# A change to a kernel

A Trainium2 kernel in Tile for eight cores. Each change is traced through the code before it is run; then its result is given, and at the end why.

## The inputs

From the reference program:

~~~python
D_MODEL = 1024
BATCH = 1
SEQ = 1024
DEPTH = 2
HEAD_DIM = 64
EPS = 1e-6
SWA_Q_HEADS = 8
SWA_KV_HEADS = 2
SWA_GROUP = SWA_Q_HEADS // SWA_KV_HEADS
WINDOW = 128
BLOCK = 128
SWA_WIDTH = SWA_Q_HEADS * HEAD_DIM
KV_WIDTH = SWA_KV_HEADS * HEAD_DIM
SSM_WIDTH = D_MODEL // 2
SSM_GROUP_CH = 16
SSM_GROUPS = SSM_WIDTH // SSM_GROUP_CH
SSM_STATE = 64
DT_MIN = 0.001
DT_MAX = 0.1
EVEN_IN = SWA_WIDTH + 2 * KV_WIDTH + SSM_WIDTH
EVEN_MIX = SWA_WIDTH + SSM_WIDTH
SB_HEADS = D_MODEL // HEAD_DIM
SB_WIDTH = SB_HEADS * HEAD_DIM
SB_BLOCK = 128
D_FF = -(-8 * D_MODEL // (3 * 256)) * 256
N_EVEN = (DEPTH + 1) // 2
N_ODD = DEPTH // 2
kernel_name = "hybrid_swa_s5_stickbreaking_trunk"
~~~

The reference program's inputs, by name, type and shape, before any split over the cores:

~~~text
x: bfloat16 [1, 1024, 1024]
even_norm: bfloat16 [1, 1024]
even_w_in: bfloat16 [1, 1024, 1280]
q_norm: bfloat16 [1, 64]
k_norm: bfloat16 [1, 64]
sinks: bfloat16 [1, 8]
ssm_a_re: bfloat16 [1, 32, 64]
ssm_a_im: bfloat16 [1, 32, 64]
ssm_b_re: bfloat16 [1, 32, 64, 16]
ssm_b_im: bfloat16 [1, 32, 64, 16]
ssm_c_re: bfloat16 [1, 32, 16, 64]
ssm_c_im: bfloat16 [1, 32, 16, 64]
ssm_d: bfloat16 [1, 512]
ssm_log_dt: bfloat16 [1, 32]
ssm_w_glu: bfloat16 [1, 512, 512]
ssm_b_glu: bfloat16 [1, 512]
even_w_out: bfloat16 [1, 1024, 1024]
odd_norm: bfloat16 [1, 1024]
odd_w_in: bfloat16 [1, 1024, 3072]
odd_w_out: bfloat16 [1, 1024, 1024]
ffn_norm: bfloat16 [2, 1024]
ffn_w_gate: bfloat16 [2, 1024, 2816]
ffn_w_up: bfloat16 [2, 1024, 2816]
ffn_w_down: bfloat16 [2, 2816, 1024]
~~~

## The kernel

This version passes the check below. Parts that the changes do not touch are left out, as marked.

~~~python
import concourse.bass as bass
import concourse.tile as tile
from concourse import mybir
from concourse.replica_groups import get_cc_xor_peer_info
F32, BF16, I32 = mybir.dt.float32, mybir.dt.bfloat16, mybir.dt.int32
AF = mybir.ActivationFunctionType
ALU = mybir.AluOpType
AX = mybir.AxisListType
ET = mybir.EngineType
GROUPS = [list(range(8))]
P = 128
D = 1024
KB = 8
DFF = 2816
EPS = 1e-6
TWO_PI = 6.283185
RND = 12582912.0
DBG = None
def input_shard_spec():
    c8 = ("core_a", "core_b", "hbm")
    return {
        "x": (None, c8, None),
# ... lines 23 to 32 left out
def kernel(tc, ins, outs):
    nc = tc.nc
    out = outs[0]
    V, S, G, T = nc.vector, nc.scalar, nc.gpsimd, nc.tensor
    def dbg(name, ap):
        if DBG is not None:
            DBG(nc, name, ap)
    with (
        tc.sbuf_pool(name="const", bufs=1) as const,
        tc.sbuf_pool(name="wgu", bufs=4) as wgu,
        tc.sbuf_pool(name="wdn", bufs=3) as wdn,
        tc.sbuf_pool(name="keep", bufs=1) as keep,
    ):
        psum = tc.psum_pool(name="ps", bufs=8)
        ps = psum.__enter__()
        pid = nc.sync.partition_id()
        def bank(name):
            return ps.tile([P, 512], F32, name=name, tag="b")
        def bank16(name):
            return ps.tile([P, 1024], BF16, name=name, tag="b")
        history = []
        def load(dst, src, after=()):
            d = nc.sync.dma_start(out=dst, in_=src)
            for x in (*history[-3:-2], *after):
                if x is not None:
                    tc.add_manual_dep(d.ins, x.ins.name, mybir.DependencyInfo(mybir.DependencyClass.Sync, mybir.DependencyReason.DATA))
            history.append(d)
        def ffn_tiles(l):
            wgv = ins["ffn_w_gate"][l].rearrange("(k p) n -> p k n", p=P)
            wuv = ins["ffn_w_up"][l].rearrange("(k p) n -> p k n", p=P)
            wdv = ins["ffn_w_down"][l].rearrange("(k p) n -> p k n", p=P)
            gu, dn, todo = [], [], []
            for j in range(6):
                w = 512 if j < 5 else 256
                t = wgu.tile([P, 2, KB, 512], BF16, name=f"gu{l}_{j}", tag="gu")
                for i, src in enumerate((wgv, wuv)):
                    for kh in range(2):
                        todo.append((t[:, i, 4 * kh : 4 * kh + 4, 0:w], src[:, 4 * kh : 4 * kh + 4, 512 * j : 512 * j + w]))
                gu.append(t)
                pool = wdn if l == 0 or j < 3 else wdx
                t = pool.tile([P, 4, D], BF16, name=f"dn{l}_{j}", tag="dn")
                for kh in range(0, w // P, 2):
                    todo.append((t[:, kh : kh + 2, :], wdv[:, 4 * j + kh : 4 * j + kh + 2, :]))
                dn.append(t)
            return gu, dn, todo
        ph1 = tc.sbuf_pool(name="ph1", bufs=1)
        p1 = ph1.__enter__()
        wg = p1.tile([P, 4, 512], BF16, name="wg")
        wo = p1.tile([P, 8, D], BF16, name="wo")
        gu0, dn0, todo0 = ffn_tiles(0)
        mix0 = tc.sbuf_pool(name="mix0", bufs=1)
        m0 = mix0.__enter__()
        f32t = lambda nm, shp, tag=None: m0.tile(shp, F32, name=nm, tag=tag or nm)
        b16t = lambda nm, shp, tag=None: m0.tile(shp, BF16, name=nm, tag=tag or nm)
# ... lines 87 to 92 left out
        yr = keep.tile([P, 512], BF16, name="yr")
        orr = keep.tile([P, 512], BF16, name="orr")
        ro = keep.tile([P, 8, P], BF16, name="ro")
        xo = keep.tile([P, D], BF16, name="xo")
        prj = tc.sbuf_pool(name="prj", bufs=1)
        mp = prj.__enter__()
        win = mp.tile([P, KB, 1280], BF16, name="win")
        xh = mp.tile([P, KB, P], BF16, name="xh")
        xl = mp.tile([P, KB, P], BF16, name="xl")
        order = tc.manual_schedule(engines={ET.PE, ET.Activation, ET.DVE, ET.Pool, ET.SP})
        order.__enter__()
        bc = lambda ap, shape: ap.to_broadcast(shape)
        rows_a = b16t("rows_a", [P, P])
        c_in = b16t("c_in", [48, 4, 64])
# ... lines 107 to 114 left out
        rows_n = const.tile([24, P], BF16, name="rows_n")
# ... lines 116 to 120 left out
        wv = ins["even_w_in"][0].rearrange("(k p) n -> p k n", p=P)
        dma = nc.sync.dma_start
        first = [
            lambda: dma(out=rows_a[32:34, :], in_=ins["ssm_a_re"][0].rearrange("(j g) n -> j (g n)", g=2)),
            lambda: dma(out=rows_a[64:66, :], in_=ins["ssm_a_im"][0].rearrange("(j g) n -> j (g n)", g=2)),
            lambda: dma(out=d_in[:], in_=ins["ssm_d"][0].rearrange("(g p) -> g p", p=16)),
            lambda: dma(out=c_in[0:16], in_=ins["ssm_c_re"][0].rearrange("g p n -> p g n")),
            lambda: dma(out=c_in[32:48], in_=ins["ssm_c_im"][0].rearrange("g p n -> p g n")),
            lambda: dma(out=b_re[:], in_=ins["ssm_b_re"][0].rearrange("(j g) n p -> (g n) j p", g=2)),
            lambda: dma(out=b_im[:], in_=ins["ssm_b_im"][0].rearrange("(j g) n p -> (g n) j p", g=2)),
        ]
        dma(out=xo[:], in_=ins["x"][0])
        S.dma_start(out=rows_g[:], in_=ins["even_norm"][0].rearrange("(k p) -> k p", p=P))
        S.dma_start(out=dt_in[:], in_=ins["ssm_log_dt"][0].rearrange("(j g) -> j g", g=2))
        for k in range(KB):
            dma(out=win[:, k, :], in_=wv[:, k, :])
            if k < len(first):
                first[k]()
        dma(out=gq[:], in_=ins["q_norm"][:, :].to_broadcast([P, 64]))
# ... lines 140 to 144 left out
        for _ in range(3):
            load(*todo0.pop(0))
        ident = const.tile([P, P], BF16, name="ident")
        G.memset(ident[:], 1.0)
        G.affine_select(out=ident[:], in_=ident[:], pattern=[[-1, P]], compare_op=ALU.is_equal, fill=0.0, base=0, channel_multiplier=1)
        m05 = const.tile([P, 10], F32, name="m05")
        V.memset(m05[:], -0.5)
        halfpi = const.tile([P, 1], F32, name="halfpi")
        V.memset(halfpi[:], TWO_PI / 4)
        cnt_i = m0.tile([P, 145], I32, name="cnt_i")
# ... lines 155 to 158 left out
        G.tensor_copy(out=cnt[:], in_=cnt_i[:])
        mask = b16t("mask", [P, 2, 256])
        NEG = -1e30
        G.memset(mask[:], 0.0)
        G.memset(mask[:, 1, 0:P], NEG)
        G.affine_select(out=mask[:, 0, 0:P], in_=mask[:, 0, 0:P], pattern=[[1, P]], compare_op=ALU.is_gt, fill=NEG, base=0, channel_multiplier=-1)
# ... lines 165 to 171 left out
        V.memset(h[:], 0.0)
        def rsqrt(v, y, t, ss, scale, filler=()):
            filler = list(filler)
            def fill():
                if filler:
                    filler.pop(0)()
            V.tensor_scalar(out=v, in0=ss, scalar1=scale, scalar2=EPS, op0=ALU.mult, op1=ALU.add)
            fill()
            V.tensor_scalar(out=y.bitcast(I32), in0=v.bitcast(I32), scalar1=-0.5, scalar2=1597463007.0, op0=ALU.mult, op1=ALU.add)
            fill()
            for _ in range(2):
                V.tensor_tensor(out=t, in0=y, in1=y, op=ALU.mult)
                fill()
                V.scalar_tensor_tensor(out=t, in0=t, scalar=-0.5, in1=v, op0=ALU.mult, op1=ALU.mult)
                fill()
                V.scalar_tensor_tensor(out=y, in0=t, scalar=1.5, in1=y, op0=ALU.add, op1=ALU.mult)
                fill()
            for f in filler:
                f()
        def rpow(out, ss, n, count):
            G.tensor_scalar(out=out, in0=ss, scalar1=count * EPS, scalar2=None, op0=ALU.add)
            G.tensor_tensor(out=out, in0=out, in1=m05[:, 0:n], op=ALU.pow)
# ... lines 194 to 197 left out
        G.tensor_scalar(out=rx[:], in0=rx[:], scalar1=32.0, scalar2=None, op0=ALU.mult)
# ... lines 199 to 203 left out
        V.tensor_copy(out=rows_a[0:2, :].rearrange("j (g n) -> j g n", g=2), in_=bc(dt_in[:].unsqueeze(2), [2, 2, 64]))
        V.tensor_copy(out=gev[:], in_=gp_[:, 0:8])
        def x_split(hf, ks_):
            for k in ks_:
                V.scalar_tensor_tensor(out=xl[:, k, :], in0=tpx[:, k * P : k * P + P], scalar=gev[:, k : k + 1], in1=xh[:, k, :], op0=ALU.mult, op1=ALU.subtract)
        def x_high(hf):
            V.tensor_tensor(out=xh[:, 4 * hf : 4 * hf + 4, :], in0=tpx[:, 512 * hf : 512 * hf + 512].rearrange("p (k t) -> p k t", k=4), in1=bc(gev[:, 4 * hf : 4 * hf + 4].unsqueeze(2), [P, 4, P]), op=ALU.mult)
        pu_, pk_, pq_ = bank("pu_"), bank("pk_"), bank("pq_")
        def project(k):
            st, sp = k == 0, k == KB - 1
            T.matmul(pk_[:, 0:256], lhsT=xh[:, k, :], rhs=win[:, k, 512:768], start=st, stop=False)
            T.matmul(pu_[:], lhsT=xh[:, k, :], rhs=win[:, k, 768:1280], start=st, stop=sp)
            T.matmul(pq_[:], lhsT=xh[:, k, :], rhs=win[:, k, 0:512], start=st, stop=False)
            T.matmul(pk_[:, 0:P], lhsT=xl[:, k, :], rhs=win[:, k, 512:640], start=False, stop=sp)
            T.matmul(pq_[:], lhsT=xl[:, k, :], rhs=win[:, k, 0:512], start=False, stop=sp)
# ... lines 219 to 221 left out
        V.tensor_copy(out=rows_a[96:100, :].rearrange("g (s p) -> g s p", s=8), in_=bc(d_in[:].unsqueeze(1), [4, 8, 16]))
# ... lines 223 to 229 left out
        V.tensor_copy(out=smv[:], in_=smp[:, 0:P])
# ... lines 231 to 235 left out
        G.tensor_tensor(out=fr[:], in0=ai, in1=dt_[:], op=ALU.mult)
        G.tensor_scalar(out=fr[:], in0=fr[:], scalar1=0.15915494309189535, scalar2=None, op0=ALU.mult)
        G.tensor_tensor(out=ex[:], in0=ar, in1=dt_[:], op=ALU.mult)
        NT_ = 145
# ... lines 240 to 250 left out
        G.tensor_tensor(out=gqk[:], in0=gq[:], in1=gk[:], op=ALU.mult)
        G.tensor_scalar(out=gqk[:], in0=gqk[:], scalar1=0.125, scalar2=None, op0=ALU.mult)
        V.tensor_scalar(out=r1[:], in0=tt[:], scalar1=RND, scalar2=-RND, op0=ALU.add, op1=ALU.add)
        V.tensor_tensor(out=tt[:], in0=tt[:], in1=r1[:], op=ALU.subtract)
        V.tensor_scalar(out=r1[:], in0=tt[:], scalar1=0.25, scalar2=RND, op0=ALU.add, op1=ALU.add)
        V.scalar_tensor_tensor(out=r1[:], in0=r1[:], scalar=-RND, in1=tt[:], op0=ALU.add, op1=ALU.subtract)
# ... lines 257 to 259 left out
        warm = f32t("warm", [P, 1])
        S.activation(warm[:], m05[:, 0:1], AF.Exp)
        den, t2, lm1, wr, wi = [f32t(n, [P, 2]) for n in ("den", "t2", "lm1", "wr", "wi")]
        V.tensor_tensor(out=den[:], in0=ar, in1=ar, op=ALU.mult)
        V.tensor_tensor(out=t2[:], in0=ai, in1=ai, op=ALU.mult)
        V.tensor_tensor(out=den[:], in0=den[:], in1=t2[:], op=ALU.add)
        V.reciprocal(out=den[:], in_=den[:])
# ... lines 267 to 275 left out
        V.tensor_copy(out=c_re[:], in_=cpv[:, :, 0:16])
        V.tensor_copy(out=c_im[:], in_=cpv[:, :, 32:48])
        lr, li = f32t("lr", [P, 2, 17]), f32t("li", [P, 2, 17])
        V.tensor_tensor(out=li[:], in0=mg[:], in1=sn[:, :, 0:17], op=ALU.mult)
        V.tensor_tensor(out=lr[:], in0=mg[:], in1=cs[:, :, 0:17], op=ALU.mult)
# ... lines 281 to 284 left out
        G.tensor_scalar(out=cni[:], in0=c_im[:], scalar1=-1.0, scalar2=None, op0=ALU.mult)
# ... lines 286 to 288 left out
        V.tensor_tensor(out=wb[:], in0=l1i, in1=ai, op=ALU.mult)
        V.tensor_tensor(out=wi[:], in0=l1i, in1=ar, op=ALU.mult)
        V.tensor_scalar(out=lm1[:], in0=l1r, scalar1=-1.0, scalar2=None, op0=ALU.add)
        V.tensor_tensor(out=wr[:], in0=lm1[:], in1=ar, op=ALU.mult)
        V.tensor_tensor(out=wa[:], in0=lm1[:], in1=ai, op=ALU.mult)
        V.tensor_tensor(out=wr[:], in0=wr[:], in1=wb[:], op=ALU.add)
        V.tensor_tensor(out=wi[:], in0=wi[:], in1=wa[:], op=ALU.subtract)
        V.tensor_tensor(out=wr[:], in0=wr[:], in1=den[:], op=ALU.mult)
        V.tensor_tensor(out=wi[:], in0=wi[:], in1=den[:], op=ALU.mult)
        def cmul(nm, xr, xi, yr, yi, shp, eng, outr, outi, conj=None):
            a, b, c, d = [m0.tile(shp, F32, name=nm + e, tag=f"cm{e}_{shp[1]}_{eng is G}")[:] for e in "abcd"]
            step = lambda o, p, q, op: (lambda: eng.tensor_tensor(out=o, in0=p, in1=q, op=op))
            return [
                step(a, xr, yr, ALU.mult), step(b, xi, yi, ALU.mult), step(c, xr, yi if conj is None else conj, ALU.mult),
                step(outr, a, b, ALU.subtract), step(d, xi, yr, ALU.mult), step(outi, c, d, ALU.add if conj is None else ALU.subtract),
            ]
# ... lines 305 to 334 left out
        ks = b16t("ks", [P, 2, 2, 2, 64])
# ... lines 336 to 342 left out
        S.copy(out=qs[:, :, 0, :], in_=pqv)
        for f in wrev[0]:
            f()
        V.tensor_reduce(out=sks[:], in_=sqk[:], axis=AX.X, op=ALU.add)
        rsqrt(fv[:], fk[:], ft[:], sks[:], 1.0 / 64, filler=wrev[1])
        V.tensor_scalar(out=fk[:], in0=fk[:], scalar1=rx[:], scalar2=None, op0=ALU.mult)
# ... lines 349 to 352 left out
        V.tensor_tensor(out=qs[:, :, 1, :], in0=pqv, in1=qs[:, :, 0, :], op=ALU.subtract)
        for d2 in range(2):
            V.tensor_tensor(out=ks[:, :, 1, d2, :], in0=kn[:], in1=ks[:, :, 0, 0, :], op=ALU.subtract)
        V.tensor_reduce(out=sqs[:], in_=sq[:], axis=AX.X, op=ALU.add)
        cc0 = tc.collective(replica_groups=GROUPS, shared_outs=[ur[:], vb[:], qkr[:], nfq[:]], sems=2)
        cc = cc0.__enter__()
        sem_u, sem_q = cc.sems
        inc = cc.remote_dma_broadcast_einops(ur[:], usd[:], remote_sem=sem_u, rearrange="R (c s) S f -> S (R c) s f", sizes={"c": 16, "s": 8})
        inc += cc.remote_dma_broadcast_einops(vb[:], vsd[:].rearrange("p a b d -> p (a b) d"), remote_sem=sem_u, rearrange="R p S f -> S p R f")
        cc.wait_inc(sem_u, inc, acquire=[ur[:], vb[:]])
        trig_u = cc.last_trigger
        for _ in range(3):
# ... lines 365 to 375 left out
        S.copy(out=v2[:].rearrange("p a b -> p (a b)"), in_=v2p[:, 0:512])
        S.copy(out=uc[:], in_=ur[:].rearrange("p s (g q) -> p g s q", g=4))
# ... lines 378 to 382 left out
        G.tensor_scalar(out=fqd[:, :, 0], in0=fqd[:, :, 0], scalar1=rx[:], scalar2=-8.0, op0=ALU.mult, op1=ALU.mult)
        V.tensor_copy(out=qksd[:, :, 0:P], in_=qtp[:].rearrange("p (s t) -> p s t", s=8))
        S.copy(out=kts[:].rearrange("p a b -> p (a b)"), in_=ktp[:, 0:512])
        V.tensor_copy(out=qksd[:, :, P:].rearrange("p (a b) f -> p a b f", a=2), in_=bc(kts[:].unsqueeze(2), [P, 2, 4, 256]))
        inc = cc.remote_dma_broadcast_einops(qkr[:], qksd[:], remote_sem=sem_q, rearrange="R p S f -> S p R f")
        inc += cc.remote_dma_broadcast_einops(nfq[:], fqd[:], remote_sem=sem_q, rearrange="R p S f -> S p R f")
        cc.wait_inc(sem_q, inc, acquire=[qkr[:], nfq[:]])
        trig_q = cc.last_trigger
        cc0.__exit__(None, None, None)
# ... lines 392 to 398 left out
        f32a = lambda nm, shp, tag=None: ma.tile(shp, F32, name=nm, tag=tag or nm)
        b16a = lambda nm, shp, tag=None: ma.tile(shp, BF16, name=nm, tag=tag or nm)
# ... lines 401 to 406 left out
        S.copy(out=u[:].rearrange("p a b -> p (a b)"), in_=up[:, 0:512])
# ... lines 408 to 421 left out
        for g2 in range(2):
            S.copy(out=m1[:].rearrange("p (j g) t -> p g j t", g=2)[:, g2], in_=m1p[g2][:, 0:256].rearrange("p (j t) -> p j t", j=2))
        ct, st = cs[:, :, 17:145], sn[:, :, 17:145]
        xpv = xp[:].rearrange("p (r j c) -> p r j c", r=2, j=2)
        z = f32a("z", [P, 2, 2, P])
        za, zb, zc, zd = [f32a(n, [P, 2, P]) for n in ("za", "zb", "zc", "zd")]
        V.tensor_tensor(out=za[:], in0=xpv[:, 0], in1=ct, op=ALU.mult)
        V.tensor_tensor(out=zb[:], in0=xpv[:, 1], in1=st, op=ALU.mult)
        V.tensor_tensor(out=zc[:], in0=xpv[:, 1], in1=ct, op=ALU.mult)
        V.tensor_tensor(out=zd[:], in0=xpv[:, 0], in1=st, op=ALU.mult)
        V.tensor_tensor(out=z[:, 0], in0=za[:], in1=zb[:], op=ALU.add)
        V.tensor_tensor(out=z[:, 1], in0=zc[:], in1=zd[:], op=ALU.subtract)
        gs = f32a("gs", [P, 2, 2, P])
        V.tensor_tensor_scan(out=gs[:].rearrange("p a b c -> p (a b c)"), data0=m8[:].rearrange("p a c -> p (a c)"), data1=z[:].rearrange("p a b c -> p (a b c)"), initial=0.0, op0=ALU.mult, op1=ALU.add)
        nsnk = f32a("nsnk", [P, 1])
        fq = f32a("fq", [P, 8])
        G.tensor_scalar(out=nsnk[:], in0=snk[:], scalar1=-1.0, scalar2=None, op0=ALU.mult)
        G.tensor_scalar(out=fq[:], in0=nfq[:, :, 0], scalar1=-1.0, scalar2=None, op0=ALU.mult)
# ... lines 440 to 442 left out
        def scores(i):
            scs[i] = bank(f"sc{i}")
            for n in (2 * i, 2 * i + 1):
                o = scs[i][:, 256 * (n % 2) : 256 * (n % 2) + 256]
                T.matmul(o, lhsT=ident[:], rhs=mask[:, 1 if n == 0 else 0, :], start=True, stop=False)
                k0 = max(n - 1, 0)
                for e in range(2):
                    T.matmul(o[:, 256 - (n + 1 - k0) * P :], lhsT=qkr[:, n, 0:P], rhs=qkr[:, k0 : n + 1, P + e * P : 2 * P + e * P], start=False, stop=(e == 1))
        def rowmax(i):
            m = mx[:, 2 * i : 2 * i + 2]
            V.reduce_max(out=m, in_=scs[i][:].rearrange("p (n k) -> p n k", n=2), axis=AX.X)
            V.tensor_tensor(out=m, in0=m, in1=nfq[:, 2 * i : 2 * i + 2, 0], op=ALU.mult)
            V.tensor_scalar(out=m, in0=m, scalar1=nsnk[:], scalar2=None, op0=ALU.min)
        def exps(i):
            for n in (2 * i, 2 * i + 1):
                S.activation(pr[:, n, :], scs[i][:, 256 * (n % 2) : 256 * (n % 2) + 256], AF.Exp, scale=fq[:, n : n + 1], bias=mx[:, n : n + 1], accum_out=rs[:, n : n + 1])
        def denom(hf):
            h4 = slice(4 * hf, 4 * hf + 4)
            V.tensor_tensor(out=rs[:, h4], in0=rs[:, h4], in1=es[:, h4], op=ALU.add)
            V.tensor_scalar(out=rs[:, h4], in0=rs[:, h4], scalar1=0.25, scalar2=None, op0=ALU.mult)
            V.reciprocal(out=rs[:, h4], in_=rs[:, h4])
        ptps, ptts, opp = {}, {}, {}
        def pflip(i):
            ptps[i] = bank16(f"ptp{i}")
            ptts[i] = b16a(f"pt{i}", [P, 4, P])
            for n2 in range(2):
                for b in range(2):
                    T.transpose(ptps[i][:, (2 * n2 + b) * P : (2 * n2 + b + 1) * P], pr[:, 2 * i + n2, b * P : b * P + P], ident[:])
        def pcopy(i, eng):
            eng(out=ptts[i][:].rearrange("p a b -> p (a b)"), in_=ptps[i][:, 0:512])
        def pv(i):
            if i % 2 == 0:
                opp[i // 2] = bank(f"op{i // 2}")
            for n in (2 * i, 2 * i + 1):
                o = opp[i // 2][:, (n % 4) * 64 : (n % 4) * 64 + 64]
                if n > 0:
                    T.matmul(o, lhsT=ptts[i][:, 2 * (n % 2), :], rhs=vb[:, n - 1, :], start=True, stop=False)
                T.matmul(o, lhsT=ptts[i][:, 2 * (n % 2) + 1, :], rhs=vb[:, n, :], start=(n == 0), stop=True)
        def oout(hf):
            h4 = slice(4 * hf, 4 * hf + 4)
            V.tensor_tensor(out=osb[:, h4, :], in0=opp[hf][:, 0:256].rearrange("p (n d) -> p n d", n=4), in1=bc(rs[:, h4].unsqueeze(2), [P, 4, 64]), op=ALU.mult)
        scores(0)
        V.tensor_tensor(out=za[:], in0=gs[:, 0], in1=ct, op=ALU.mult)
        G.tensor_tensor(out=zc[:], in0=gs[:, 1], in1=ct, op=ALU.mult)
        V.tensor_tensor(out=zb[:], in0=gs[:, 1], in1=st, op=ALU.mult)
        V.tensor_tensor(out=zd[:], in0=gs[:, 0], in1=st, op=ALU.mult)
        V.tensor_tensor(out=h[:, 0, :, 1 : P + 1], in0=za[:], in1=zb[:], op=ALU.subtract)
        V.tensor_tensor(out=h[:, 1, :, 1 : P + 1], in0=zc[:], in1=zd[:], op=ALU.add)
        rowmax(0)
        scores(1)
        yp = [bank("yp0"), bank("yp1")]
        for j in range(2):
            for g2 in range(2):
                T.matmul(yp[g2][:, j * P : j * P + P], lhsT=u[:, 2 * j + g2, :], rhs=m1[:, 2 * j + g2, :], start=True, stop=False)
                T.matmul(yp[g2][:, j * P : j * P + P], lhsT=u[:, 2 * j + g2, :], rhs=dmat[:, 2 * j + g2, :], start=False, stop=False)
            for ri, m in enumerate((m3r, m3i)):
                for g2 in range(2):
                    r0 = 64 * g2
# ... lines 501 to 506 left out
        for g2 in range(2):
            S.activation(y2[:, g2, :], yp[g2][:, 0:256], AF.Square)
        V.tensor_scalar(out=y2[:], in0=y2[:], scalar1=0.044715, scalar2=1.0, op0=ALU.mult, op1=ALU.add)
        for g2 in range(2):
            V.tensor_tensor(out=y2[:, g2, :], in0=y2[:, g2, :], in1=yp[g2][:, 0:256], op=ALU.mult)
# ... lines 512 to 517 left out
        for g2 in range(2):
            for j in range(2):
                V.scalar_tensor_tensor(out=ysb[:, :, 32 * j + 16 * g2 : 32 * j + 16 * g2 + 16], in0=yt[:, g2, P * j : P * j + P].rearrange("p (t q) -> p t q", t=8), scalar=1.0, in1=yp[g2][:, P * j : P * j + P].rearrange("p (t q) -> p t q", t=8), op0=ALU.add, op1=ALU.mult)
        cc1 = tc.collective(replica_groups=GROUPS, shared_outs=[yr[:], orr[:]], sems=2)
        cc = cc1.__enter__()
        inc = cc.remote_dma_broadcast_einops(yr[:].rearrange("p (r f) -> p r f", r=8), ysb[:], remote_sem=cc.sems[0], rearrange="R (S c) s f -> S (c s) R f", sizes={"c": 16, "s": 8})
        cc.wait_inc(cc.sems[0], inc, acquire=[yr[:]])
        trig_y = cc.last_trigger
        rowmax(3)
        exps(3)
# ... lines 528 to 536 left out
        pflip(3)
        pcopy(3, S.copy)
        oout(0)
        pv(2)
        pv(3)
        denom(1)
        oout(1)
        inc = cc.remote_dma_broadcast_einops(orr[:].rearrange("p (r f) -> p r f", r=8), osb[:], remote_sem=cc.sems[1], rearrange="R p S f -> S p R f")
        cc.wait_inc(cc.sems[1], inc, acquire=[orr[:]])
        trig = cc.last_trigger
        cc1.__exit__(None, None, None)
        dbg("ysb", ysb[:])
        dbg("osb", osb[:])
        def all_to_all(dst, src):
            with tc.collective(replica_groups=GROUPS, shared_outs=[dst], sems=1) as cc:
                inc = cc.remote_dma_broadcast_einops(dst, src, remote_sem=cc.sems[0], rearrange="R p S f -> S p R f")
                cc.wait_inc(cc.sems[0], inc, acquire=[dst])
                return cc.last_trigger
        for _ in range(2):
            load(*todo0.pop(0), after=[trig_y])
        for t in todo0:
            load(*t, after=[trig])
        def flip4(nm, src):
            tp = bank16(nm + "p")
            dst = p1.tile([P, 4, P], BF16, name=nm)
            for k in range(4):
                T.transpose(tp[:, k * P : k * P + P], src[:, k * P : k * P + P], ident[:])
            S.copy(out=dst[:, 0:2].rearrange("p a b -> p (a b)"), in_=tp[:, 0:256])
            V.tensor_copy(out=dst[:, 2:4].rearrange("p a b -> p (a b)"), in_=tp[:, 256:512])
            return dst
        gp = bank("gp")
        T.matmul(gp[:], lhsT=ones1[:], rhs=bglu[:], start=True, stop=False)
        yT = flip4("yT", yr)
        for k in range(4):
            T.matmul(gp[:], lhsT=yT[:, k, :], rhs=wg[:, k, :], start=False, stop=(k == 3))
        th = p1.tile([P, 512], BF16, name="th")
        yg = p1.tile([P, 512], BF16, name="yg")
        for hf in range(2):
            c = slice(256 * hf, 256 * hf + 256)
            S.activation(th[:, c], gp[:, c], AF.Tanh, scale=0.25)
            V.scalar_tensor_tensor(out=yg[:, c], in0=th[:, c], scalar=1.0, in1=yr[:, c], op0=ALU.add, op1=ALU.mult)
        ygT = flip4("ygT", yg)
        xpy = [bank(f"xpy{hf}") for hf in range(2)]
        xpo = [bank(f"xpo{hf}") for hf in range(2)]
        for k in range(4):
            for hf in range(2):
                T.matmul(xpy[hf][:], lhsT=ygT[:, k, :], rhs=wo[:, 4 + k, hf * 512 : hf * 512 + 512], start=(k == 0), stop=(k == 3))
        x1 = keep.tile([P, D], F32, name="x1", tag="xa")
        x1b = keep.tile([P, D], BF16, name="x1b", tag="xb")
        oT = flip4("oT", orr)
        for hf in range(2):
            V.scalar_tensor_tensor(out=x1[:, hf * 512 : hf * 512 + 512], in0=xpy[hf][:], scalar=0.25, in1=xo[:, hf * 512 : hf * 512 + 512], op0=ALU.mult, op1=ALU.add)
        for hf in range(2):
            for k in range(4):
                T.matmul(xpo[hf][:], lhsT=oT[:, k, :], rhs=wo[:, k, hf * 512 : hf * 512 + 512], start=(k == 0), stop=(k == 3))
        for hf in range(2):
            V.scalar_tensor_tensor(out=x1b[:, hf * 512 : hf * 512 + 512], in0=xpo[hf][:], scalar=0.25, in1=x1[:, hf * 512 : hf * 512 + 512], op0=ALU.mult, op1=ALU.add)
        rnp = bank16("rnp")
        T.transpose(rnp[:, 0:24], rows_n[:], ident[0:24, 0:24])
        gn = const.tile([P, 24], F32, name="gn")
        S.copy(out=gn[:], in_=rnp[:, 0:24])
        g_ffn, g_odd = [gn[:, 0:8], gn[:, 8:16]], gn[:, 16:24]
        order.__exit__(None, None, None)
        att.__exit__(None, None, None)
        mix0.__exit__(None, None, None)
        ph1.__exit__(None, None, None)
        wdx_ = tc.sbuf_pool(name="wdx", bufs=3)
        wdx = wdx_.__enter__()
        ph2 = tc.sbuf_pool(name="ph2", bufs=1)
        p2 = ph2.__enter__()
        wo1 = p2.tile([P, 8, D], BF16, name="wo1")
        wq = p2.tile([P, KB, 384], BF16, name="wq")
        wqv = ins["odd_w_in"][0].rearrange("(k p) n -> p k n", p=P)
        wo1v = ins["odd_w_out"][0].rearrange("(r p) n -> p r n", p=P)
        for i in range(3):
            load(wq[:, :, i * P : i * P + P], wqv[:, :, bass.ds(i * D + pid * P, P)])
        def norm_t(pool, nm, xr, gain):
            jk = pool.tile([P, D], BF16, name=nm + "jk")
            s1 = pool.tile([P, 2], F32, name=nm + "s1")
            for hf in range(2):
                S.activation(jk[:, hf * 512 : hf * 512 + 512], xr[:, hf * 512 : hf * 512 + 512], AF.Square, accum_out=s1[:, hf : hf + 1])
            s2 = pool.tile([P, 1], F32, name=nm + "s2")
            G.tensor_tensor(out=s2[:], in0=s1[:, 0:1], in1=s1[:, 1:2], op=ALU.add)
            r = pool.tile([P, 1], F32, name=nm + "r")
            rpow(r[:], s2[:], 1, D)
            hn = pool.tile([P, D], BF16, name=nm + "hn")
            ht = [pool.tile([P, 2, P], BF16, name=nm + f"ht{i}") for i in range(4)]
            for i in range(4):
                V.tensor_scalar(out=hn[:, i * 256 : i * 256 + 256], in0=xr[:, i * 256 : i * 256 + 256], scalar1=r[:], scalar2=32.0, op0=ALU.mult, op1=ALU.mult)
                tp = bank16(nm + f"tp{i}")
                for k in range(2):
                    T.transpose(tp[:, k * P : k * P + P], hn[:, (2 * i + k) * P : (2 * i + k + 1) * P], ident[:])
                V.tensor_tensor(out=ht[i][:], in0=tp[:, 0:256].rearrange("p (k t) -> p k t", k=2), in1=bc(gain[:, 2 * i : 2 * i + 2].unsqueeze(2), [P, 2, P]), op=ALU.mult)
            return ht
        def ffn(l, xr, xb, gu, dn, cols, finish):
            with tc.sbuf_pool(name=f"ffn{l}", bufs=2) as fp:
                ht = []
                for i in range(2):
                    tp = bank16(f"xt{l}_{i}")
                    t = fp.tile([P, 4, P], BF16, name=f"ht{l}_{i}")
                    for k in range(4):
                        T.transpose(tp[:, k * P : k * P + P], xb[:, (4 * i + k) * P : (4 * i + k + 1) * P], ident[:])
                    for k in range(2):
                        S.activation(t[:, k, :], tp[:, k * P : k * P + P], AF.Copy, scale=g_ffn[l][:, 4 * i + k : 4 * i + k + 1])
                    V.tensor_tensor(out=t[:, 2:4, :], in0=tp[:, 256:512].rearrange("p (k t) -> p k t", k=2), in1=g_ffn[l][:, 4 * i + 2 : 4 * i + 4].unsqueeze(2).to_broadcast([P, 2, P]), op=ALU.mult)
                    ht.append(t)
                jk = fp.tile([P, D], BF16, name=f"jk{l}")
                rr = fp.tile([P, 1], F32, name=f"rr{l}")
                S.activation(jk[:], xr[:], AF.Square, accum_out=rr[:])
                rpow(rr[:], rr[:], 1, D)
                G.tensor_scalar(out=rr[:], in0=rr[:], scalar1=32.0, scalar2=None, op0=ALU.mult)
                acc = [bank(f"acc{l}_{i}") for i in range(len(cols))]
                hh, hT = {}, {}
                def up(j, between):
                    w = 512 if j < 5 else 256
                    pg, pu = bank(f"pg{l}_{j}"), bank(f"pu{l}_{j}")
                    for i, pp in enumerate((pg, pu)):
                        for k in range(KB):
                            T.matmul(pp[:, 0:w], lhsT=ht[k // 4][:, k % 4, :], rhs=gu[j][:, i, k, 0:w], start=(k == 0), stop=(k == KB - 1))
                        if i == 0 and between is not None:
                            flip(between)
                    sg = fp.tile([P, 512], F32, name=f"sg{l}_{j}", tag="sg")
                    S.activation(sg[:, 0:w], pg[:, 0:w], AF.Silu, scale=rr[:])
                    hh[j] = fp.tile([P, 512], BF16, name=f"hh{l}_{j}", tag="hh")
                    V.scalar_tensor_tensor(out=hh[j][:, 0:w], in0=pu[:, 0:w], scalar=rr[:], in1=sg[:, 0:w], op0=ALU.mult, op1=ALU.mult)
                def flip(j):
                    w = 512 if j < 5 else 256
                    tp = bank16(f"ft{l}_{j}")
                    for k in range(w // P):
                        T.transpose(tp[:, k * P : k * P + P], hh[j][:, k * P : k * P + P], ident[:])
                    hT[j] = fp.tile([P, 4, P], BF16, name=f"hT{l}_{j}", tag="hT" if len(cols) == 2 else f"hT{j}", bufs=2 if len(cols) == 2 else 1)
                    V.tensor_copy(out=hT[j][:, 0 : w // P, :].rearrange("p a b -> p (a b)"), in_=tp[:, 0:w])
                def down(j, which):
                    w = 512 if j < 5 else 256
                    for k in range(w // P):
                        for i in which:
                            a, e = cols[i]
                            T.matmul(acc[i][:, 0 : e - a], lhsT=hT[j][:, k, :], rhs=dn[j][:, k, a:e], start=(j == 0 and k == 0), stop=(j == 5 and k == w // P - 1))
                with tc.manual_schedule(engines={ET.PE}):
                    early = (0, 1) if len(cols) == 2 else (0,)
                    for j in range(6):
                        up(j, j - 1 if j else None)
                        if j > 0:
                            down(j - 1, early)
                    if len(cols) == 3:
                        down(0, (1,))
                        down(1, (1,))
                    flip(5)
                    if len(cols) == 3:
                        down(2, (1,))
                    down(5, early)
                    for i in early:
                        finish(i, acc[i])
                    if len(cols) == 3:
                        for j in range(3, 6):
                            down(j, (1,))
                        finish(1, acc[1])
                        for j in range(6):
                            down(j, (2,))
                        finish(2, acc[2])
        x2 = keep.tile([P, D], F32, name="x2")
        def fin0(hf, acc):
            V.tensor_tensor(out=x2[:, hf * 512 : hf * 512 + 512], in0=acc[:], in1=x1[:, hf * 512 : hf * 512 + 512], op=ALU.add)
        def x1_full():
            for hf in range(2):
                V.scalar_tensor_tensor(out=x1[:, hf * 512 : hf * 512 + 512], in0=xpo[hf][:], scalar=0.25, in1=x1[:, hf * 512 : hf * 512 + 512], op0=ALU.mult, op1=ALU.add)
        x1_full()
        dbg("x1", x1[:])
        ffn(0, x1, x1b, gu0, dn0, [(0, 512), (512, 1024)], fin0)
        dbg("x2", x2[:])
        mix1 = tc.sbuf_pool(name="mix1", bufs=1)
        m1_ = mix1.__enter__()
        causal = m1_.tile([P, P], BF16, name="causal")
        G.memset(causal[:], 0.0)
        G.affine_select(out=causal[:], in_=causal[:], pattern=[[-1, P]], compare_op=ALU.is_gt, fill=NEG, base=0, channel_multiplier=1)
        zeros = m1_.tile([P, 1024], BF16, name="zeros")
        G.memset(zeros[:], 0.0)
        mixh = tc.sbuf_pool(name="mixh", bufs=1)
        mh = mixh.__enter__()
        ht = norm_t(mh, "no", x2, g_odd)
        H = [mh.tile([P, 8, 2, P], BF16, name=f"H{i}") for i in range(4)]
        with tc.collective(replica_groups=GROUPS, shared_outs=[h[:] for h in H], sems=4) as cc:
            for i in range(4):
                inc = cc.remote_dma_broadcast_einops(H[i][:], ht[i][:], remote_sem=cc.sems[i], repeat="R p k t -> S p R k t")
                cc.wait_inc(cc.sems[i], inc, acquire=[H[i][:]])
            trig = cc.last_trigger
        gu1, dn1, todo1 = ffn_tiles(1)
        for i in range(4):
            load(wo1[:, 2 * i : 2 * i + 2, :], wo1v[:, 2 * i : 2 * i + 2, :], after=[trig])
        for t in todo1:
            load(*t)
        qT = m1_.tile([P, 1024], BF16, name="qT")
        kT = m1_.tile([P, 1024], BF16, name="kT")
        vv = m1_.tile([P, 8, P], BF16, name="vv")
        pp = [[bank(f"pq{i}{hf}") for hf in range(2)] for i in range(3)]
        for k in range(KB):
            hk = H[k // 2][:, :, k % 2, :]
            for i in range(2):
                for hf in range(2):
                    T.matmul(pp[i][hf][:], lhsT=wq[:, k, i * P : i * P + P], rhs=hk[:, 4 * hf : 4 * hf + 4, :], start=(k == 0), stop=(k == KB - 1))
            for r in range(8):
                T.matmul(pp[2][r // 4][:, (r % 4) * P : (r % 4) * P + P], lhsT=hk[:, r, :], rhs=wq[:, k, 2 * P : 3 * P], start=(k == 0 and r % 4 == 0), stop=(k == KB - 1 and r % 4 == 3))
        for hf in range(2):
            S.copy(out=qT[:, 512 * hf : 512 * hf + 512], in_=pp[0][hf][:])
            V.tensor_copy(out=kT[:, 512 * hf : 512 * hf + 512], in_=pp[1][hf][:])
        for hf in range(2):
            V.tensor_copy(out=vv[:, 4 * hf : 4 * hf + 4, :].rearrange("p a b -> p (a b)"), in_=pp[2][hf][:])
        mixh.__exit__(None, None, None)
        psum.__exit__(None, None, None)
        mixs = tc.sbuf_pool(name="mixs", bufs=3)
        ms = mixs.__enter__()
        psz = tc.psum_pool(name="psz", bufs=2)
        pz = psz.__enter__()
        so = m1_.tile([P, 8, P], BF16, name="so")
        cum = [ms.tile([P, 1025], F32, name=f"cum{i}", tag=f"cum{i}", bufs=1) for i in range(3)]
        for c in cum:
            G.memset(c[:, 1024:1025], 1.0)
        items = [(qb, h_) for qb in (1, 3, 5, 7, 6, 4, 2, 0) for h_ in range(2)]
        sg, wt, wT, po = {}, {}, {}, {}
        def logits(i):
            qb, h_ = items[i]
            r0, n = 64 * h_, (qb + 1) * P
            zp = pz.tile([P, 1024], F32, name=f"zp{i}", tag="zp")
            for a in range(0, n, 512):
                e = min(a + 512, n)
                T.matmul(zp[:, a:e], lhsT=qT[r0 : r0 + 64, qb * P : n], rhs=kT[r0 : r0 + 64, a:e], start=True, stop=(e < n))
            T.matmul(zp[:, n - P : n], lhsT=ident[:], rhs=causal[:], start=False, stop=True)
            sg[i] = ms.tile([P, 1024], F32, name=f"sg{i}", tag="sg")
            S.activation(sg[i][:, 0:n], zp[:, 0:n], AF.Sigmoid, scale=-0.125)
        def scan(i):
            n = (items[i][0] + 1) * P
            c = cum[i % 3]
            V.tensor_tensor_scan(out=c[:, 1024 - n : 1024][:, ::-1], data0=sg[i][:, 0:n][:, ::-1], data1=zeros[:, 0:n], initial=1.0, op0=ALU.mult, op1=ALU.add)
            wt[i] = ms.tile([P, 1024], BF16, name=f"wt{i}", tag="wt")
            G.tensor_tensor(out=wt[i][:, 0:n], in0=c[:, 1025 - n : 1025], in1=c[:, 1024 - n : 1024], op=ALU.subtract)
        def turn(i):
            n = (items[i][0] + 1) * P
            tp = pz.tile([P, 1024], BF16, name=f"tp{i}", tag="tp")
            for a in range(0, n, P):
                T.transpose(tp[:, a : a + P], wt[i][:, a : a + P], ident[:])
            wT[i] = ms.tile([P, 1024], BF16, name=f"wT{i}", tag="wT")
            S.copy(out=wT[i][:, 0:n], in_=tp[:, 0:n])
        def values(i):
            qb, h_ = items[i]
            r0 = 64 * h_
            if h_ == 0:
                po[qb] = pz.tile([P, P], F32, name=f"po{qb}", tag="po")
            for kb in range(qb + 1):
                T.matmul(po[qb][r0 : r0 + 64, :], lhsT=vv[:, kb, r0 : r0 + 64], rhs=wT[i][:, kb * P : kb * P + P], start=(kb == 0), stop=(kb == qb))
            if h_ == 1:
                S.copy(out=so[:, qb, :], in_=po[qb][:])
        NI = len(items)
        with tc.manual_schedule(engines={ET.PE, ET.Activation, ET.DVE, ET.Pool}):
            logits(0)
            for s_ in range(NI + 4):
# ... lines 792 to 797 left out
                if 0 <= s_ - 3 < NI:
                    values(s_ - 3)
        dbg("so", so[:])
        psz.__exit__(None, None, None)
        psum = tc.psum_pool(name="ps2", bufs=8)
        ps = psum.__enter__()
        all_to_all(ro[:], so[:])
        mixs.__exit__(None, None, None)
        mix1.__exit__(None, None, None)
        x3b = keep.tile([P, D], BF16, name="x3b", tag="xb")
        x3 = keep.tile([P, D], F32, name="x3", tag="xa")
        for hf in range(2):
            xp3 = bank(f"xp3_{hf}")
            for r in range(8):
                T.matmul(xp3[:], lhsT=ro[:, r, :], rhs=wo1[:, r, hf * 512 : hf * 512 + 512], start=(r == 0), stop=(r == 7))
            V.tensor_tensor(out=x3b[:, hf * 512 : hf * 512 + 512], in0=xp3[:], in1=x2[:, hf * 512 : hf * 512 + 512], op=ALU.add)
            V.tensor_tensor(out=x3[:, hf * 512 : hf * 512 + 512], in0=xp3[:], in1=x2[:, hf * 512 : hf * 512 + 512], op=ALU.add)
        dbg("x3", x3[:])
        ph2.__exit__(None, None, None)
        cols1 = [(0, 512), (512, 768), (768, 1024)]
        with tc.sbuf_pool(name="fin", bufs=1) as fin:
            ya = [fin.tile([P, 8, e - a], BF16, name=f"ya{i}") for i, (a, e) in enumerate(cols1)]
            for t in ya:
                G.memset(t[:], 0.0)
            cc = tc.collective(replica_groups=GROUPS, shared_outs=[t[:] for t in ya], sems=3)
            tcc = cc.__enter__()
            def fin1(i, acc):
                a, e = cols1[i]
                V.tensor_tensor(out=ya[i][:, 0, :], in0=acc[:, 0 : e - a], in1=x3[:, a:e], op=ALU.add)
                for arm in tc.SwitchCoreId([ET.Pool], n=128):
                    r = arm.logical % 8
                    if r:
                        to = get_cc_xor_peer_info(arm.logical, r)
                        tcc.remote_dma(ya[i][:, r, :], ya[i][:, 0, :], remote_sem=tcc.sems[i], pid=to.peer_pid, routing_id=to.peer_routing_id, dma_engine_mask=to.peer_dma_mask)
                    else:
                        if i == 0:
                            tcc.wait_entry_barrier(synchronizes=[t[:] for t in ya])
                        inc = 0
                        for q in range(1, 8):
                            inc += get_cc_xor_peer_info(arm.logical + q, q).peer_dma_mask.bit_count()
                        tcc.wait_inc(tcc.sems[i], inc, acquire=[ya[i][:]])
                nc.sync.dma_start(out=out[0].rearrange("(r p) d -> p r d", p=P)[:, :, a:e], in_=ya[i][:])
            ffn(1, x3, x3b, gu1, dn1, cols1, fin1)
            cc.__exit__(None, None, None)
        wdx_.__exit__(None, None, None)
        psum.__exit__(None, None, None)
~~~

## The check

Each version is built for the chip and then run in the instruction-level simulator with its race detector on. The run must end, and the outputs must be finite and agree with the reference within bounds. A version can fail by a data race, a semaphore race, a deadlock, NaN or inf, wrong values, a read of memory that it has not written, or a refusal by the build. The simulator fills memory that was never written with NaN and refuses most reads of bytes that still belong to an earlier tile. Tile gives a tile its slot at its first write; tiles of one tag take their slots in the order in which the code first writes them, while other ready work may be reordered; a deadlock over slots is found when the kernel is built.

## Change 1, to the kernel above

~~~diff
--- before.py
+++ after.py
@@ -50,6 +50,10 @@
             return ps.tile([P, 512], F32, name=name, tag="b")
         def bank16(name):
             return ps.tile([P, 1024], BF16, name=name, tag="b")
+        def warm_up(n, src):
+            w = bank("warm")
+            for _ in range(n):
+                T.matmul(w[:], lhsT=ident[:], rhs=src, start=True, stop=True)
         history = []
         def load(dst, src, after=()):
             d = nc.sync.dma_start(out=dst, in_=src)
@@ -547,11 +551,6 @@
         cc1.__exit__(None, None, None)
         dbg("ysb", ysb[:])
         dbg("osb", osb[:])
-        def all_to_all(dst, src):
-            with tc.collective(replica_groups=GROUPS, shared_outs=[dst], sems=1) as cc:
-                inc = cc.remote_dma_broadcast_einops(dst, src, remote_sem=cc.sems[0], rearrange="R p S f -> S p R f")
-                cc.wait_inc(cc.sems[0], inc, acquire=[dst])
-                return cc.last_trigger
         for _ in range(2):
             load(*todo0.pop(0), after=[trig_y])
         for t in todo0:
@@ -612,17 +611,17 @@
             load(wq[:, :, i * P : i * P + P], wqv[:, :, bass.ds(i * D + pid * P, P)])
         def norm_t(pool, nm, xr, gain):
             jk = pool.tile([P, D], BF16, name=nm + "jk")
-            s1 = pool.tile([P, 2], F32, name=nm + "s1")
-            for hf in range(2):
-                S.activation(jk[:, hf * 512 : hf * 512 + 512], xr[:, hf * 512 : hf * 512 + 512], AF.Square, accum_out=s1[:, hf : hf + 1])
-            s2 = pool.tile([P, 1], F32, name=nm + "s2")
-            G.tensor_tensor(out=s2[:], in0=s1[:, 0:1], in1=s1[:, 1:2], op=ALU.add)
-            r = pool.tile([P, 1], F32, name=nm + "r")
-            rpow(r[:], s2[:], 1, D)
+            s1 = pool.tile([P, 4], F32, name=nm + "s1")
+            for i, (a, e) in enumerate(((0, 512), (512, 768), (768, 1024))):
+                S.activation(jk[:, a:e], xr[:, a:e], AF.Square, accum_out=s1[:, i : i + 1])
+            V.tensor_tensor(out=s1[:, 3:4], in0=s1[:, 0:1], in1=s1[:, 1:2], op=ALU.add)
+            V.tensor_tensor(out=s1[:, 3:4], in0=s1[:, 3:4], in1=s1[:, 2:3], op=ALU.add)
+            v, r, t_ = [pool.tile([P, 1], F32, name=nm + n) for n in ("v", "r", "t")]
+            rsqrt(v[:], r[:], t_[:], s1[:, 3:4], 1.0 / D)
             hn = pool.tile([P, D], BF16, name=nm + "hn")
             ht = [pool.tile([P, 2, P], BF16, name=nm + f"ht{i}") for i in range(4)]
             for i in range(4):
-                V.tensor_scalar(out=hn[:, i * 256 : i * 256 + 256], in0=xr[:, i * 256 : i * 256 + 256], scalar1=r[:], scalar2=32.0, op0=ALU.mult, op1=ALU.mult)
+                V.tensor_scalar(out=hn[:, i * 256 : i * 256 + 256], in0=xr[:, i * 256 : i * 256 + 256], scalar1=r[:], scalar2=None, op0=ALU.mult)
                 tp = bank16(nm + f"tp{i}")
                 for k in range(2):
                     T.transpose(tp[:, k * P : k * P + P], hn[:, (2 * i + k) * P : (2 * i + k + 1) * P], ident[:])
@@ -666,9 +665,9 @@
                         T.transpose(tp[:, k * P : k * P + P], hh[j][:, k * P : k * P + P], ident[:])
                     hT[j] = fp.tile([P, 4, P], BF16, name=f"hT{l}_{j}", tag="hT" if len(cols) == 2 else f"hT{j}", bufs=2 if len(cols) == 2 else 1)
                     V.tensor_copy(out=hT[j][:, 0 : w // P, :].rearrange("p a b -> p (a b)"), in_=tp[:, 0:w])
-                def down(j, which):
+                def down(j, which, ks=None):
                     w = 512 if j < 5 else 256
-                    for k in range(w // P):
+                    for k in ks or range(w // P):
                         for i in which:
                             a, e = cols[i]
                             T.matmul(acc[i][:, 0 : e - a], lhsT=hT[j][:, k, :], rhs=dn[j][:, k, a:e], start=(j == 0 and k == 0), stop=(j == 5 and k == w // P - 1))
@@ -676,19 +675,16 @@
                     early = (0, 1) if len(cols) == 2 else (0,)
                     for j in range(6):
                         up(j, j - 1 if j else None)
-                        if j > 0:
+                        if 0 < j < 5:
                             down(j - 1, early)
-                    if len(cols) == 3:
-                        down(0, (1,))
-                        down(1, (1,))
+                    down(4, early, range(0, 3))
                     flip(5)
-                    if len(cols) == 3:
-                        down(2, (1,))
-                    down(5, early)
+                    down(4, early, range(3, 4))
                     for i in early:
+                        down(5, (i,))
                         finish(i, acc[i])
                     if len(cols) == 3:
-                        for j in range(3, 6):
+                        for j in range(6):
                             down(j, (1,))
                         finish(1, acc[1])
                         for j in range(6):
@@ -696,7 +692,9 @@
                         finish(2, acc[2])
         x2 = keep.tile([P, D], F32, name="x2")
         def fin0(hf, acc):
-            V.tensor_tensor(out=x2[:, hf * 512 : hf * 512 + 512], in0=acc[:], in1=x1[:, hf * 512 : hf * 512 + 512], op=ALU.add)
+            for a in (0, 256) if hf else (0,):
+                e = 512 if a or not hf else 256
+                V.tensor_tensor(out=x2[:, hf * 512 + a : hf * 512 + e], in0=acc[:, a:e], in1=x1[:, hf * 512 + a : hf * 512 + e], op=ALU.add)
         def x1_full():
             for hf in range(2):
                 V.scalar_tensor_tensor(out=x1[:, hf * 512 : hf * 512 + 512], in0=xpo[hf][:], scalar=0.25, in1=x1[:, hf * 512 : hf * 512 + 512], op0=ALU.mult, op1=ALU.add)
@@ -713,13 +711,17 @@
         G.memset(zeros[:], 0.0)
         mixh = tc.sbuf_pool(name="mixh", bufs=1)
         mh = mixh.__enter__()
+        warm1 = m1_.tile([P, 1], F32, name="warm1")
         ht = norm_t(mh, "no", x2, g_odd)
         H = [mh.tile([P, 8, 2, P], BF16, name=f"H{i}") for i in range(4)]
-        with tc.collective(replica_groups=GROUPS, shared_outs=[h[:] for h in H], sems=4) as cc:
-            for i in range(4):
-                inc = cc.remote_dma_broadcast_einops(H[i][:], ht[i][:], remote_sem=cc.sems[i], repeat="R p k t -> S p R k t")
-                cc.wait_inc(cc.sems[i], inc, acquire=[H[i][:]])
-            trig = cc.last_trigger
+        cc2 = tc.collective(replica_groups=GROUPS, shared_outs=[*(h[:] for h in H), ro[:]], sems=5)
+        cc = cc2.__enter__()
+        for i in range(4):
+            inc = cc.remote_dma_broadcast_einops(H[i][:], ht[i][:], remote_sem=cc.sems[i], repeat="R p k t -> S p R k t")
+            cc.wait_inc(cc.sems[i], inc, acquire=[H[i][:]])
+        trig = cc.last_trigger
+        S.activation(warm1[:], m05[:, 0:1], AF.Sigmoid)
+        warm_up(10, wq[:, 0:2, 0:256])
         gu1, dn1, todo1 = ffn_tiles(1)
         for i in range(4):
             load(wo1[:, 2 * i : 2 * i + 2, :], wo1v[:, 2 * i : 2 * i + 2, :], after=[trig])
@@ -739,8 +741,8 @@
         for hf in range(2):
             S.copy(out=qT[:, 512 * hf : 512 * hf + 512], in_=pp[0][hf][:])
             V.tensor_copy(out=kT[:, 512 * hf : 512 * hf + 512], in_=pp[1][hf][:])
-        for hf in range(2):
-            V.tensor_copy(out=vv[:, 4 * hf : 4 * hf + 4, :].rearrange("p a b -> p (a b)"), in_=pp[2][hf][:])
+        S.copy(out=vv[:, 0:4, :].rearrange("p a b -> p (a b)"), in_=pp[2][0][:])
+        V.tensor_copy(out=vv[:, 4:8, :].rearrange("p a b -> p (a b)"), in_=pp[2][1][:])
         mixh.__exit__(None, None, None)
         psum.__exit__(None, None, None)
         mixs = tc.sbuf_pool(name="mixs", bufs=3)
@@ -748,7 +750,7 @@
         psz = tc.psum_pool(name="psz", bufs=2)
         pz = psz.__enter__()
         so = m1_.tile([P, 8, P], BF16, name="so")
-        cum = [ms.tile([P, 1025], F32, name=f"cum{i}", tag=f"cum{i}", bufs=1) for i in range(3)]
+        cum = [ms.tile([P, 1025], F32, name=f"cum{i}", tag=f"cum{i}", bufs=1) for i in range(4)]
         for c in cum:
             G.memset(c[:, 1024:1025], 1.0)
         items = [(qb, h_) for qb in (1, 3, 5, 7, 6, 4, 2, 0) for h_ in range(2)]
@@ -765,10 +767,11 @@
             S.activation(sg[i][:, 0:n], zp[:, 0:n], AF.Sigmoid, scale=-0.125)
         def scan(i):
             n = (items[i][0] + 1) * P
-            c = cum[i % 3]
+            c = cum[i % 4]
             V.tensor_tensor_scan(out=c[:, 1024 - n : 1024][:, ::-1], data0=sg[i][:, 0:n][:, ::-1], data1=zeros[:, 0:n], initial=1.0, op0=ALU.mult, op1=ALU.add)
-            wt[i] = ms.tile([P, 1024], BF16, name=f"wt{i}", tag="wt")
-            G.tensor_tensor(out=wt[i][:, 0:n], in0=c[:, 1025 - n : 1025], in1=c[:, 1024 - n : 1024], op=ALU.subtract)
+            wt[i] = ms.tile([P, 1024], BF16, name=f"wt{i}", tag="wt", bufs=4)
+            E = V if i >= 14 or i in (7, 11) else G
+            E.tensor_tensor(out=wt[i][:, 0:n], in0=c[:, 1025 - n : 1025], in1=c[:, 1024 - n : 1024], op=ALU.subtract)
         def turn(i):
             n = (items[i][0] + 1) * P
             tp = pz.tile([P, 1024], BF16, name=f"tp{i}", tag="tp")
@@ -801,30 +804,36 @@
         psz.__exit__(None, None, None)
         psum = tc.psum_pool(name="ps2", bufs=8)
         ps = psum.__enter__()
-        all_to_all(ro[:], so[:])
+        inc = cc.remote_dma_broadcast_einops(ro[:], so[:], remote_sem=cc.sems[4], rearrange="R p S f -> S p R f")
+        cc.wait_inc(cc.sems[4], inc, acquire=[ro[:]])
+        cc2.__exit__(None, None, None)
+        S.activation(warm1[:], m05[:, 0:1], AF.Silu)
+        order = tc.manual_schedule(engines={ET.PE, ET.DVE})
+        order.__enter__()
+        warm_up(12, wo1[:, 0, 0:512])
         mixs.__exit__(None, None, None)
         mix1.__exit__(None, None, None)
         x3b = keep.tile([P, D], BF16, name="x3b", tag="xb")
         x3 = keep.tile([P, D], F32, name="x3", tag="xa")
+        xp3 = [bank(f"xp3_{hf}") for hf in range(2)]
         for hf in range(2):
-            xp3 = bank(f"xp3_{hf}")
             for r in range(8):
-                T.matmul(xp3[:], lhsT=ro[:, r, :], rhs=wo1[:, r, hf * 512 : hf * 512 + 512], start=(r == 0), stop=(r == 7))
-            V.tensor_tensor(out=x3b[:, hf * 512 : hf * 512 + 512], in0=xp3[:], in1=x2[:, hf * 512 : hf * 512 + 512], op=ALU.add)
-            V.tensor_tensor(out=x3[:, hf * 512 : hf * 512 + 512], in0=xp3[:], in1=x2[:, hf * 512 : hf * 512 + 512], op=ALU.add)
+                T.matmul(xp3[hf][:], lhsT=ro[:, r, :], rhs=wo1[:, r, hf * 512 : hf * 512 + 512], start=(r == 0), stop=(r == 7))
+        for dst in (x3b, x3):
+            for hf in range(2):
+                V.tensor_tensor(out=dst[:, hf * 512 : hf * 512 + 512], in0=xp3[hf][:], in1=x2[:, hf * 512 : hf * 512 + 512], op=ALU.add)
+        order.__exit__(None, None, None)
         dbg("x3", x3[:])
         ph2.__exit__(None, None, None)
-        cols1 = [(0, 512), (512, 768), (768, 1024)]
+        cols1 = [(0, 512), (512, 896), (896, 1024)]
         with tc.sbuf_pool(name="fin", bufs=1) as fin:
             ya = [fin.tile([P, 8, e - a], BF16, name=f"ya{i}") for i, (a, e) in enumerate(cols1)]
-            for t in ya:
-                G.memset(t[:], 0.0)
             cc = tc.collective(replica_groups=GROUPS, shared_outs=[t[:] for t in ya], sems=3)
             tcc = cc.__enter__()
             def fin1(i, acc):
                 a, e = cols1[i]
                 V.tensor_tensor(out=ya[i][:, 0, :], in0=acc[:, 0 : e - a], in1=x3[:, a:e], op=ALU.add)
-                for arm in tc.SwitchCoreId([ET.Pool], n=128):
+                for arm in tc.SwitchCoreId([ET.Pool, ET.SP], n=128):
                     r = arm.logical % 8
                     if r:
                         to = get_cc_xor_peer_info(arm.logical, r)
@@ -836,7 +845,7 @@
                         for q in range(1, 8):
                             inc += get_cc_xor_peer_info(arm.logical + q, q).peer_dma_mask.bit_count()
                         tcc.wait_inc(tcc.sems[i], inc, acquire=[ya[i][:]])
-                nc.sync.dma_start(out=out[0].rearrange("(r p) d -> p r d", p=P)[:, :, a:e], in_=ya[i][:])
+                        nc.sync.dma_start(out=out[0].rearrange("(r p) d -> p r d", p=P)[:, :, a:e], in_=ya[i][:])
             ffn(1, x3, x3b, gu1, dn1, cols1, fin1)
             cc.__exit__(None, None, None)
         wdx_.__exit__(None, None, None)
~~~

### Trace

1. The hunks in order.
- `warm_up` is new: one `bank("warm")` (tag "b") written by `n` matmuls.
- `all_to_all` is removed.
- `norm_t`: `s1` becomes [P,4], three ACT sums, DVE adds, `rsqrt` in place of `rpow`, new [P,1] tiles v and t.
- `down` gains `ks`, and the order of `down`/`flip`/`finish` changes.
- `fin0` splits the second half of `x2` at 256.
- `warm1` is added in `m1_`; `cc2` covers four H tiles and `ro` with 5 semaphores and stays open longer.
- The first `vv` half moves to ACT.
- `cum` goes 3 to 4, tag "wt" 3 to 4, and some subtractions move to DVE.
- `ro` is sent inside `cc2`; a second warm-up is added; `xp3` becomes a list of its two banks, under a manual PE/DVE order.
- `cols1` becomes 512/384/128; the `ya` memsets go; SP joins the core switch and the output DMA moves into the r == 0 arm.

2. `warm_up(10, wq[:, 0:2, 0:256])`: the rhs is 2 x 256 = 512 bf16 columns, and the output is [P,512] fp32, 2048 bytes, exactly one bank. The Trainium skill's PSUM page limits one matmul output to that bank. `wq` was filled by three loads of 128 columns over all 8 k blocks, so columns 0..255 are written. `ident` is written long before the first call, and the closure resolves `ident` and `ps` at call time. The first call finds pool "ps" open and the second finds "ps2" open. Does the unread bank hold a slot for ever? Its only accessors are these matmuls, so its release follows them. The next six `pp` banks plus one warm bank fit the eight slots.

3. `norm_t`. ACT writes `s1` columns 0, 1, 2; DVE writes column 3 as 0+1, then 3+2. All four are written before `rsqrt` reads `s1[:, 3:4]`. With scale 1/1024, v = mean + EPS, and two Newton steps give 1/sqrt(v). The old form was (sum + 1024 EPS)^-0.5 times 32, which is the same number, so dropping `scalar2=32.0` is consistent. The integer step on `y.bitcast(I32)` works on an fp32 [P,1] tile of equal width. v, r and t are all written before being read.

4. `fin0`: hf=0 gives a=0, e=512. hf=1 gives a=0, e=256, then a=256, e=512. `x2` 0..1023 is covered exactly once, and the ACT pieces 0–512, 512–768, 768–1024 match those pieces.

5. `ffn` layer 0, two columns.
- Trip j=0: `up(0)` only.
- j=1: `up(1)` flips 0, then `down(0)` with start at k=0.
- j=4: flips 3, then `down(3)`.
- j=5: flips 4 and skips `down`.
- After the loop: `down(4, k 0..2)`, `flip(5)`, `down(4, k 3)`, then `down(5,(0,))`, finish 0, `down(5,(1,))`, finish 1.

Each (j,k) is added once per accumulator, and stop falls at j=5, k=1. Does `flip(5)` block on tag "hT" with two slots? Slots at that point hold hT4 and hT3, and hT3's last reader, `down(3)`, precedes it on PE. The slot frees without anything later. `hh` tag: hh3 was flipped in `up(4)`, so hh5's slot is free.

6. Weight slots, layer 0: dn0_3, 4, 5 wait for `down(0)`, `down(1)`, `down(2)`, all inside the loop. gu0_4 and gu0_5 wait for `up(0)` and `up(1)`. Moving `down(4)` behind `up(5)` adds no need of a slot that only `down(4)` frees within layer 0, so no cycle arises.

7. Layer 1, three columns: early is (0,). The loop and tail add every j to acc0; after finish 0, all six j go to acc1, then to acc2. The tags `hT0`..`hT5` are distinct, so all six survive. dn1 has three slots in `wdn` and three in `wdx`, so all six stay resident. acc1 starts with j=0, k=0 after finish 0; the earlier partial `down(0,(1,))` calls are gone entirely, so nothing is added twice. Widths are 512, 384 and 128, each within a bank, and `e - a` sizes `ya` and the output slices alike. The total of `ya` stays 8 x 1024 x 2 = 16384 bytes.

8. `cc2`. H[i] uses `cc.sems[i]`, i=0..3, and `ro` uses `cc.sems[4]`; each semaphore has one broadcast and one `wait_inc` of that broadcast's count, so no wait can be met by another stream's increments. Dropping the separate collective drops its entry barrier. Can a fast peer write `ro` too early? `ro` is in `keep` and listed in `shared_outs`; its only printed local reader is the `xp3` matmul, after `wait_inc(..., acquire=[ro[:]])`. The printed lines give its bytes no earlier tile to overwrite.

9. `mixh.__exit__` now comes while `cc2` is open, and the mixs tiles may take H's bytes. Late remote writes? All four H waits precede the q/k/v matmuls, so every H arrival has landed. Would `cc2.__exit__` touch H again and so tie H's release to a point after `so`? No printed line shows such an access; the builder's action there stays an open risk, not a finding.

10. Attention. `cum[i % 4]`: item 4 reuses item 0's buffer and item 15 uses buffer 3. Column 1024 is set for all four by `for c in cum`. `wt` has four slots, freed by `turn(i-4)`. Lines 792 to 797 are left out; `values(s_ - 3)` closes each trip. DVE takes i = 7, 11, 14, 15: two fp32 SBUF inputs and a bf16 SBUF output over the same partitions, legal there. It follows the scan of the same item, and the dependency on `c` is visible to the scheduler, which matters because the vector page says its drain does not protect a same-engine read.

11. Space: growth is 4100 + 2048, about 6 KiB, beside wgu 65536, wdn and wdx 24576 each. The total is not formed here.

12. Tail. `xp3` is two banks, read by DVE for `x3b` then `x3`; all eight `r` are accumulated per bank. The tags xb and xa take over x1b and x1, whose readers end with ffn 0. `warm1` is rewritten with `m05` as input before `mix1.__exit__`. `warm_up(12, wo1[:, 0, 0:512])` reads loaded weights before `ph2` exits.

13. The `ya` memset. Core r sends slot 0 to core r xor r = 0, slot r. On core 0, slot 0 comes from DVE and slots 1..7 from the seven peers; the count loops q = 1..7. The output DMA reads all eight slots only in the r == 0 arm, after `tcc.wait_inc(..., acquire=[ya[i][:]])`. Other arms read only slot 0. So no unwritten slot is read, which was the memset's purpose while every core ran the DMA.

14. Early arrivals on core 0: `wait_entry_barrier(synchronizes=[...])` lists all three `ya` and is reached after the first DVE write. Earlier tiles in those bytes, such as `wo1`, were last read before `x3`, which ffn 1 consumes. SP in the switch is needed because the DMA is in the arm; its loads precede by data. Other cores no longer write `out`, but their earlier content was one block plus zeros, which could not match a full reference, so core 0's copy must be the one compared.

15. Weighing: no printed line yields a fault. The riskiest new access is the eight-slot read of `ya[i][:]` without the memset, closed by the `wait_inc` in the same arm. What remains is H leaving its pool inside `cc2`, and the space total, not formed here. The forecast is a pass.

Verdict before the run: it passes the check (chance of passing: 73 in 100).

### Result

The version passed the check.

## Why change 1 passed

A near version failed with a data race:

~~~text
concourse.bass_interp.WorkerRaceCondition: Worker process crashed during simulation: 1 (exit code 1)
Worker 1 raised bass_rust.RaceCondition: Multi-core race on ya0_1794: prior op issued by core 0, current op issued by core 6 (detected on core 0)
WRITE(ya0_1794) without proper synchronization with prior op WRITE(ya0_1794) which is core 0 Pool instruction #76, but this WRITE is only synchronized with core 0 Pool instructions through #72.
Prior Instruction I-1826 :  PL Memset wait:S[DMAHOSTGEN2_88]>=64 out=[dt.bfloat16@ya0_1794_set:[[4096, 128], [1, 4096]]] mode=Const constant=0  update:S[Pool_88]++1 layer=timed_kernel
[cut]
~~~

From that version to this one:

~~~diff
--- before.py
+++ after.py
@@ -628,5 +628,5 @@
                 V.tensor_tensor(out=ht[i][:], in0=tp[:, 0:256].rearrange("p (k t) -> p k t", k=2), in1=bc(gain[:, 2 * i : 2 * i + 2].unsqueeze(2), [P, 2, P]), op=ALU.mult)
             return ht
-        def ffn(l, xr, xb, gu, dn, cols, finish, setup=lambda: None):
+        def ffn(l, xr, xb, gu, dn, cols, finish):
             with tc.sbuf_pool(name=f"ffn{l}", bufs=2) as fp:
                 ht = []
@@ -645,5 +645,4 @@
                 rpow(rr[:], rr[:], 1, D)
                 G.tensor_scalar(out=rr[:], in0=rr[:], scalar1=32.0, scalar2=None, op0=ALU.mult)
-                setup()
                 acc = [bank(f"acc{l}_{i}") for i in range(len(cols))]
                 hh, hT = {}, {}
@@ -835,5 +834,5 @@
                 a, e = cols1[i]
                 V.tensor_tensor(out=ya[i][:, 0, :], in0=acc[:, 0 : e - a], in1=x3[:, a:e], op=ALU.add)
-                for arm in tc.SwitchCoreId([ET.Pool], n=128):
+                for arm in tc.SwitchCoreId([ET.Pool, ET.SP], n=128):
                     r = arm.logical % 8
                     if r:
@@ -847,6 +846,6 @@
                             inc += get_cc_xor_peer_info(arm.logical + q, q).peer_dma_mask.bit_count()
                         tcc.wait_inc(tcc.sems[i], inc, acquire=[ya[i][:]])
-                nc.sync.dma_start(out=out[0].rearrange("(r p) d -> p r d", p=P)[:, :, a:e], in_=ya[i][:])
-            ffn(1, x3, x3b, gu1, dn1, cols1, fin1, lambda: [G.memset(t[:], 0.0) for t in ya])
+                        nc.sync.dma_start(out=out[0].rearrange("(r p) d -> p r d", p=P)[:, :, a:e], in_=ya[i][:])
+            ffn(1, x3, x3b, gu1, dn1, cols1, fin1)
             cc.__exit__(None, None, None)
         wdx_.__exit__(None, None, None)
~~~

The riskiest place is the end of the kernel, where the `ya` memsets are gone while `out` is still written from all eight slots. Two facts from the code keep it right. A core writes only `ya[i][:, 0, :]` locally, while peers push into `ya[i][:, r, :]` with r from 1 to 7. The output `dma_start` now stands in the r == 0 arm, after `tcc.wait_inc(..., acquire=[ya[i][:]])`. That call executes nothing itself, but the DMA, a later read of an acquired buffer, waits for that arm's count. No core reads a slot that nobody wrote, so no zero fill is needed.

The near version had the output DMA after the join, so every core read all eight slots, and the cores other than core 0 needed zeros. It filled them through `setup()` inside `ffn`, after `tcc = cc.__enter__()`. The message says core 6's write to `ya0` was ordered only after core 0's Pool instructions through #72, while the memset was #76. The signal that released core 6 therefore did not cover the memset. On that evidence, `wait_entry_barrier` standing later in the code did not protect it.

The kernel before the change had the same memsets ahead of `tc.collective`, likely inside what the signal covers. This version has no local write to slots 1 to 7 left to race. The near version was not run on a chip; a late memset there could erase arrived data.

The trace in hindsight. The forecast was right. Step 13 decided it: the only reader of all slots sits in core 0's arm behind the acquired count, so the memsets had no purpose left. One step misdescribes the change. Step 6 speaks of moving `down(4)` behind `up(5)`, but before the change trip j = 5 already ran `up(5)` and then `down(4)`; only the k = 3 part of `down(4)` moves, to behind `flip(5)`. Its finding that no cycle arises still holds. Step 14 leans on the place of `wait_entry_barrier` in the code; the near run shows that an earlier `ya` write in code order can still lie outside the release signal, so the stronger reason is that slots 1 to 7 have no local writer. The pass settles, for the simulator, the doubts of steps 9 and 11: H leaving its pool inside `cc2`, and the space total. Step 10 rested partly on left-out lines in the attention loop, and step 11 formed no total.

To carry over. When a zero fill of a remotely written buffer is removed or moved, check which cores still read the unfilled slots, and whether any remaining local write to the peers' slots falls after the collective is entered, where the ready signal may not cover it.
